# A change to a kernel

A Trainium2 kernel in Tile. Each change is traced through the code before it is run; then its result is given, and at the end why.

## The inputs

From the reference program:

~~~python
D_MODEL = 1024
BATCH = 1
SEQ = 256
DEPTH = 1
N_META = 16
BLOCK = 128
PAD_FRONT = BLOCK - N_META
HEAD_DIM = 64
FOX_HEADS = 8
SWA_Q_HEADS = 8
SWA_KV_HEADS = 2
WINDOW = 128
N_BUCKETS = 32
MAX_DISTANCE = 128
D_FF = 2816
EPS = 1e-6
NEG = -1e30
FORGET_BIAS_INIT = 2.0
FOX_W = FOX_HEADS * HEAD_DIM
SWA_QW = SWA_Q_HEADS * HEAD_DIM
SWA_KVW = SWA_KV_HEADS * HEAD_DIM
D_IN = 3 * FOX_W + FOX_HEADS + SWA_QW + 2 * SWA_KVW + 2 * D_MODEL
DEPTH_2 = 2
N_MIXERS = 2
N_A = (DEPTH_2 + 1) // 2
N_B = DEPTH_2 // 2
CHUNK = 128
A_WIDTH = D_MODEL
A_GROUPS = 8
A_GROUP_DIM = A_WIDTH // A_GROUPS
N_HEADS = 8
HEAD_DIM_2 = D_MODEL // N_HEADS // 2
V_HEAD_DIM = 2 * HEAD_DIM_2
QK_WIDTH = N_HEADS * 2 * HEAD_DIM_2
V_WIDTH = N_HEADS * V_HEAD_DIM
Q_BLOCK = 128
ROT_DIM = HEAD_DIM_2 // 4
ROPE_THETA = 500000.0
D_FF_2 = 4 * D_MODEL
PLE_DIM = 256
MAX_POS_OFFSET = 4096
RMS_EPS = 1e-6
LN_EPS = 1e-5
SUBLN_EPS = 1e-5
_drawn_inputs = setup_inputs
def setup_inputs(seed=0):
    out = dict(first_inputs(seed))
    for name, value in second_inputs(seed + 1).items():
        if name != "x":
            out[name + "_2"] = value
    return out
def setup_inputs(seed=0):
    import zlib
    import numpy as np
    out = dict(_drawn_inputs(seed))
    spreads = {}
    factors = {'forget_bias': 28.88,
     'fox_q_norm': 3.124,
     'fox_k_norm': 3.106,
     'swa_q_norm': 5.824,
     'swa_k_norm': 6.53,
     'swa_sinks': 8.0,
     'g_ple_pre_2': 4.957,
     'a_ln_g_2': 3.549,
     'a_ln_b_2': 7.77,
     'b_lam_q1_2': 8.0,
     'b_lam_k1_2': 4.471,
     'b_lam_q2_2': 8.0,
     'b_subln_g_2': 2.701,
     'ple_b_gate_2': 25.636}
    for name, (base, spread) in spreads.items():
        noise = np.random.default_rng([zlib.crc32(name.encode()), seed]).standard_normal(out[name].shape)
        drawn = base * np.exp(spread * noise) if base else spread * noise
        out[name] = __import__('jax').numpy.asarray(drawn.astype(out[name].dtype))
    for name, factor in factors.items():
        out[name] = (out[name] * factor).astype(out[name].dtype)
    return out
~~~

## The kernel

This version passes the check below. Parts that the changes do not touch are left out, as marked.

~~~python
import math
from collections import deque
from contextlib import ExitStack
import numpy as np
import concourse.bass as bass
import concourse.tile as tile
from concourse import mybir
from concourse._compat import with_exitstack
F32 = mybir.dt.float32
F32R = mybir.dt.float32r
I32 = mybir.dt.int32
ACT = mybir.ActivationFunctionType
ALU = mybir.AluOpType
PSUM = bass.MemoryType.PSUM
D = 1024
KD = 8
T = 272
M0 = 16
S = 256
FF = 22
FF2 = 32
NEG = -1e30
EPS = 1e-6
# ... lines 24 to 26 left out
OHL = OH0 + OH1
# ... lines 28 to 47 left out
CC = {"ident": 0, "ones": 128, "bones": 256, "mask": 258, "tril": 530, "invf": 658, "sgn": 659, "end": 660}
def _constants():
# ... lines 50 to 59 left out
    rot = 16
# ... lines 61 to 65 left out
    oh = np.zeros((33, OHL), np.float32)
# ... lines 67 to 80 left out
def kernel_body(ctx, tc, hT_in, w_in_all, par_in, cst_in, oh_in, tab_in, pT_in, pos_in,
                           ln_in, wsT_in, out, plan, upto=99):
    nc = tc.nc
    PEe, V, A, G = nc.tensor, nc.vector, nc.scalar, nc.gpsimd
    perm = ctx.enter_context(tc.tile_pool(name="perm", bufs=1))
    wst_p = ctx.enter_context(tc.tile_pool(name="wst", bufs=1))
    whl_p = ctx.enter_context(tc.tile_pool(name="whl", bufs=1))
    big = ctx.enter_context(tc.tile_pool(name="big", bufs=1))
    tmp = ctx.enter_context(tc.tile_pool(name="tmp", bufs=2))
    ps_p = ctx.enter_context(tc.tile_pool(name="ps", bufs=1, space=PSUM))
    drm = ctx.enter_context(tc.tile_pool(name="drm", bufs=1, space=bass.MemoryType.DRAM))
    LOOK, NST = 3, 4
# ... lines 93 to 113 stand in the diff
        prep_hi(st["u"] + 1)
        prep_lo(st["u"])
        st["u"] += 1
    def need(u):
        while st["u"] <= u + LOOK:
            ahead()
    side = []
    def start(gen):
        s = [0, gen, False]
        side.append(s)
        return s
# ... lines 125 to 155 left out
    def mm3(ps, wh, wl, xh, xl, first, last):
        PEe.matmul(ps, lhsT=wh, rhs=xh, start=first, stop=False)
        PEe.matmul(ps, lhsT=wh, rhs=xl, start=False, stop=False)
        PEe.matmul(ps, lhsT=wl, rhs=xh, start=False, stop=last)
    def mmps():
        return ps_p.tile([128, 512], F32, name="mm", tag="mm", bufs=4)
    def aux(tag):
        return ps_p.tile([128, 512], F32, name="x" + tag, tag="x" + tag, bufs=2 if tag == "o" else 1)
    def gemm(name, groups, K, rhs, ncol, evac):
        for g in groups:
            ps = [mmps() if i < 4 else aux("o") for i in range(len(g))]
            for k in range(K):
                xh, xl = rhs(k)
# ... lines 169 to 178 stand in the diff
        return tmp.tile(shape, dt, name=name, tag=name, bufs=bufs)
    def ta(shape, name):
        return tmp.tile(shape, F32, name=name, tag="ring", bufs=6)
    cst = perm.tile([128, CC["end"]], F32, name="cst")
    par = perm.tile([128, PC["end"]], F32, name="par")
    hT = perm.tile([128, KD, T], F32, name="hT")
    xt = {}
    def C(name, n, p=128):
        return cst[0:p, CC[name]:CC[name] + n]
# ... lines 188 to 207 stand in the diff
    G.memset(nhalf, -0.5)
    def split_x(src, gcol, hi, lo):
        A.activation(out=hi, in_=src, func=ACT.Copy, scale=gcol)
        V.scalar_tensor_tensor(out=lo, in0=src, scalar=gcol, in1=hi.bitcast(F32), op0=ALU.mult, op1=ALU.subtract)
    def split(src, hi, lo):
        A.activation(out=hi, in_=src, func=ACT.Copy)
        V.tensor_tensor(out=lo, in0=src, in1=hi.bitcast(F32), op=ALU.subtract)
    class Sq:
# ... lines 216 to 222 stand in the diff
            self.s.append(s)
            self.last = s
            self.n += 1
        def accum(self, i):
            if 0 < i < 7:
                V.tensor_tensor(out=self.acc, in0=self.acc, in1=self.s[i], op=ALU.add)
        def add(self, src):
            self.square(src)
            self.accum(self.n - 1)
# ... lines 232 to 259 stand in the diff
            A.activation(out=R[:, 0:ncol], in_=rp[:, 0:ncol], func=ACT.Copy)
            res["R"] = R
    def new_x():
        xt["h"] = big.tile([128, KD, T], F32R, name="xh", tag="xh")
        xt["l"] = big.tile([128, KD, T], F32R, name="xl", tag="xl")
    def xr(c0, ncol):
        h, l = xt["h"], xt["l"]
        return lambda k: (h[:, k, c0:c0 + ncol], l[:, k, c0:c0 + ncol])
    def resid(c0, gnext, sq):
        def f(m, ps):
            h = hT[:, m, c0:]
            V.scalar_tensor_tensor(out=h, in0=ps, scalar=0.5, in1=h, op0=ALU.mult, op1=ALU.add)
            split_x(h, P(gnext, m), xt["h"][:, m, c0:], xt["l"][:, m, c0:])
            sq.add(h)
        return f
    def finish(c0=M0):
        for k in range(KD):
            nc.sync.dma_start(out=out[k * 128:(k + 1) * 128, :], in_=hT[:, k, c0:c0 + S])
# ... lines 278 to 298 stand in the diff
        pend = {}
        def evac(m, ps):
            drain(rg)
# ... lines 302 to 318 stand in the diff
        sq2 = Sq(ncol)
        gemm(tag + "_w_out", [[m] for m in range(KD)], FF,
             lambda k: (ah[k // per][:, k % per], al[k // per][:, k % per]), ncol, resid(c0, gnext, sq2))
        return sq2
# ... lines 323 to 352 stand in the diff
    V.tensor_copy(out=idr, in_=ident[0:16, 0:16])
    sel = perm.tile([16, 1024], F32R, name="sel")
    V.tensor_copy(out=sel.rearrange("p (c j) -> p c j", j=64), in_=ident[0:16, 0:16].unsqueeze(2).to_broadcast([16, 16, 64]))
    gq = perm.tile([128, 2], F32, name="gq")
    V.tensor_scalar(out=gq[:, 0:1], in0=P("fox_q_norm"), scalar1=0.125, scalar2=None, op0=ALU.mult)
    V.tensor_scalar(out=gq[:, 1:2], in0=P("swa_q_norm"), scalar1=0.125, scalar2=None, op0=ALU.mult)
    nsink = perm.tile([128, 8], F32, name="nsink")
    V.tensor_scalar(out=nsink, in0=P("swa_sinks", 0, 8), scalar1=-1.0, scalar2=None, op0=ALU.mult)
# ... lines 361 to 367 stand in the diff
        kn = s0[:, 0:1088].rearrange("p (k t) -> p k t", k=4)
        kbn = s0[:, 1088:1360]
        vbn = s0[:, 1360:1744].rearrange("p (k t) -> p k t", k=3)
        qn = slot(1, [128, 4, T], F32, "qn")
        vn = slot(2, [128, 3, 512], F32, "vn")
        gate = [slot(3, [128, 8, S], F32, "ga"), slot(4, [128, 8, S], F32, "gb")]
        of = slot(5, [128, 2, 4, S], F32R, "of")
        osw = slot(6, [128, 2, 4, S], F32R, "osw")
        sb = [slot(7, [128, 4, 416], F32, "sb"), big.tile([128, 4, 416], F32, name="sbf", tag="f")]
        qbn = big.tile([128, 4, T], F32, name="qbn", tag="ep")
        hnk = big.tile([16, 4, T], F32R, name="hnk", tag="pT")
        nck = hnk[0:8, 2:4]
        def evac_R(ps, out):
            V.tensor_tensor(out=out, in0=ps, in1=res["R"][:, T - ps.shape[1]:], op=ALU.mult)
        class HeadNorm:
            def __init__(self):
                self.dst, self.g, self.sp = [], [], None
            def add(self, ps, dst, gcol):
                drain(rg)
                evac_R(ps, dst)
                s = ta([128, T], "hsq")
                A.activation(out=s, in_=dst, func=ACT.Square)
                self.dst.append(dst)
                self.g.append(gcol)
                return start(self.stat(len(self.dst) - 1, s))
            def stat(self, i, s):
                yield 3 + 2 * (i % 4)
                if self.sp is None:
                    self.sp = aux("s")
                for b, (c0, n) in enumerate(TOK3):
                    o = self.rows * b + 2 * i
                    PEe.matmul(self.sp[0:n, o:o + 2], lhsT=s[:, c0:c0 + n], rhs=C("bones", 2), start=True, stop=True)
            def gen(self):
# ... lines 401 to 413 left out
                for i, (dst, g) in enumerate(zip(self.dst, self.g)):
                    pb = aux("o")
# ... lines 416 to 422 left out
        pend = []
        gemm("wk", [[0, 1, 2, 3]], KD, x, T, lambda m, ps: pend.append(hn.add(ps, kn[:, m], P("fox_k_norm"))))
        gemm("wq", [[m] for m in range(4)], KD, x, T, lambda m, ps: pend.append(hn.add(ps, qn[:, m], gq[:, 0:1])))
        for j in range(2):
            d, o = sb[j], ebr.offset + 4 * j * OHL
            for dst, off, step, n in ((d[:, :, 0:144], 127, 8 * OHL - 1, 144), (d[:, :, 144:160], 0, 8 * OHL, 16),
                                      (d[:, :, 160:416], OH0 + 127, 8 * OHL - 1, 256)):
                nc.sync.dma_start(out=dst, in_=bass.AP(ebr.tensor, o + off, [[step, 128], [OHL, 4], [1, n]]))
        pf = mmps()
        for k in range(KD):
            xh, xl = x(k)
            mm3(pf[0:8, 0:T], wfa[:, 0, 8 * k:8 * k + 8], wfa[:, 1, 8 * k:8 * k + 8], xh, xl, k == 0, k == KD - 1)
# ... lines 435 to 453 stand in the diff
        gemm("wqb", [[m] for m in range(4)], KD, x, T, lambda m, ps: pend.append(hn2.add(ps, qbn[:, m], gq[:, 1:2])))
        gemm("wkb", [[0]], KD, x, T, lambda m, ps: pend.append(hn2.add(ps, kbn, P("swa_k_norm"))))
        def v_gen(raw, dst, c0):
            yield 3
            pv = aux("t")
            for b, (t0, n) in enumerate(TOK3):
                PEe.transpose(pv[0:n, 128 * b:128 * b + 128], raw[:, t0:t0 + n], ident)
            A.activation(out=dst[:, 0:2, c0:c0 + 128], in_=pv[:, 0:256].rearrange("p (b c) -> p b c", b=2), func=ACT.Copy)
            A.activation(out=dst[0:16, 2, c0:c0 + 128], in_=pv[0:16, 256:384], func=ACT.Copy)
        def evac_v(dst):
            def f(m, ps):
                raw = big.tile([128, T], F32, name="raw", tag="sin" if m % 2 else "cos")
                evac_R(ps, raw)
                start(v_gen(raw, dst, 128 * m))
# ... lines 468 to 476 left out
        for h in range(8):
            r = slice(64 * (h % 2), 64 * (h % 2) + 64)
            heads.append((h, r, qn[r, h // 2], kn[r, h // 2], vn[:, :, 64 * h:64 * h + 64], None, of, h // 2, h % 2))
        for t in range(4):
            for j in range(2):
                r = slice(64 * j, 64 * j + 64)
                heads.append((t + 4 * j, r, qbn[r, t], kbn[r, :], vbn[:, :, 64 * j:64 * j + 64],
                              sb[j][:, t], osw, t, j))
        hs = {}
# ... lines 486 to 492 stand in the diff
                fb = ta([128, 416], "fb")
                V.tensor_tensor(out=fb[:, 0:144], in0=pb[:, 0:144], in1=C("mask", 272)[:, 128:272], op=ALU.add)
                V.tensor_tensor(out=fb[:, 144:416], in0=pb[:, 0:272], in1=C("mask", 272), op=ALU.add)
            else:
                fb = bias
            sc = aux("s")
            PEe.matmul(sc[:, 0:144], lhsT=q[:, 16:144], rhs=k[:, 0:144], start=True, stop=True)
            PEe.matmul(sc[:, 144:416], lhsT=q[:, 144:272], rhs=k, start=True, stop=True)
            n = ta([128, 418], "ns")
            p = ta([128, 418], "pr")
            mx = tt([128, 8], "mx")
            w = 0 if bias is None else 1
            if w:
                for c0 in (144, 417):
                    G.tensor_copy(out=n[:, c0:c0 + 1], in_=nsink[:, h:h + 1])
            for b, (o0, s0_, l) in enumerate(((0, 0, 144), (145, 144, 272))):
                V.tensor_tensor_reduce(out=n[:, o0:o0 + l], in0=sc[:, s0_:s0_ + l], in1=fb[:, s0_:s0_ + l], scale=-1.0,
                                       scalar=nsink[:, h:h + 1] if w else 3e38, op0=ALU.add, op1=ALU.min,
# ... lines 511 to 516 stand in the diff
                                op0=ALU.mult)
            hs[i] = p
        def at_c(i):
            j = heads[i][8]
            p = hs[i]
            if j == 0:
                hs["o"] = aux("o")
            po = hs["o"]
            pt = aux("t")
            PEe.transpose(pt[:, 0:128], p[:, 0:128], ident)
# ... lines 527 to 535 left out
        def at_e(i):
            h, r, q, k, v, bias, o, t, j = heads[i]
            pt, pc, po = hs.pop(i)
            o0, o1 = po[r, 0:128], po[r, 128:256]
            PEe.matmul(o0, lhsT=v[:, 0], rhs=pt[:, 0:128], start=True, stop=False)
            PEe.matmul(o0, lhsT=v[0:16, 1], rhs=pc[:, 0:128], start=False, stop=True)
            PEe.matmul(o1, lhsT=v[:, 0], rhs=pt[:, 128:256], start=True, stop=False)
            PEe.matmul(o1, lhsT=v[:, 1], rhs=pt[:, 256:384], start=False, stop=False)
            PEe.matmul(o1, lhsT=v[0:16, 2], rhs=pc[:, 128:256], start=False, stop=True)
            if j:
                split(po[:, 0:256], o[:, 0, t], o[:, 1, t])
# ... lines 547 to 560 stand in the diff
                t = tt([128, T], "t")[:, 0:S]
                evac_R(ps, t)
                A.activation(out=gate[g][:, m], in_=t, func=ACT.Tanh, scale=0.5)
            return f
        gemm("wga", [[m] for m in range(KD)], KD, xs, S, evac_gate(0))
        gemm("wgb", [[m] for m in range(KD)], KD, xs, S, evac_gate(1))
        yh = slot(0, [128, KD, S], F32R, "yh")
        yl = slot(1, [128, KD, S], F32R, "yl")
        yf = slot(2, [128, KD, S], F32, "yf")
# ... lines 570 to 581 left out
        sq2 = Sq(S)
        gemm("w_out", [[0, 1, 2, 3], [4], [5], [6], [7]], KD, lambda k: (yh[:, k], yl[:, k]), S, resid(M0, gnext, sq2))
        return sq2
    sq = mixer(sq, "ffn2_norm")
# ... lines 586 to 588 left out
    def late_loads():
        w = big.tile([128, 2, KD, 128], F32, name="wsb", tag="slot3")
        g = slot(7, [128, 2, D], F32, "lnb")
        G.dma_start(out=w[:, 0], in_=wsT_in.rearrange("p (g t) -> p g t", g=KD))
        G.dma_start(out=w[:, 1], in_=bass.AP(ln_in.tensor, ln_in.offset + 2 * D, [[0, 128], [128, KD], [1, 128]]))
        G.dma_start(out=g, in_=bass.AP(ln_in.tensor, ln_in.offset, [[0, 128], [D, 2], [1, D]]))
        V.tensor_tensor(out=w[:, 0], in0=w[:, 0], in1=C("tril", 128).unsqueeze(1).to_broadcast([128, KD, 128]), op=ALU.mult)
        pi = big.tile([128, S], I32, name="posi", tag="sin")
        G.dma_start(out=pi, in_=bass.AP(pos_in.tensor, pos_in.offset, [[0, 128], [1, S]]))
        late["pos"] = pi
        late["ws"], late["bs"], late["ln"] = w[:, 0], w[:, 1], g
    sq = swiglu("ffn2", S, sq, ("g_mix_pre", 0), late_loads)
    if upto == 3:
        return finish()
    FIRST4 = [[0, 1, 2, 3]] + [[m] for m in range(4, KD)]
# ... lines 604 to 637 stand in the diff
                    sq2.accum(i)
                    if m in (3, 5, 7):
                        ahead()
            return sq2
    def proj_tokens(name, m0, evac, rg):
        h, l = xt["h"], xt["l"]
        ps = {(f, b): mmps() for f in range(2) for b in range(2)}
        for k in range(KD):
# ... lines 646 to 653 left out
        drain(rg)
# ... lines 655 to 657 left out
    pl = {}
    def ple_load(i):
        raw = big.tile([128, 2, S], F32, name="praw", tag="praw")
        G.dma_start(out=raw, in_=pT_in[:, i * 2 * S:(i + 1) * 2 * S].rearrange("p (k t) -> p k t", k=2))
        pl["p"] = big.tile([128, 2, 2, S], F32R, name="pT", tag="pT")
        split(raw, pl["p"][:, 0], pl["p"][:, 1])
        pl["e"] = big.tile([128, KD, S], F32, name="ep", tag="ep")
    def ple_proj(i, ms):
        def evac(m, ps):
# ... lines 667 to 706 stand in the diff
        yl = slot(4, [128, KD, S], F32R, "gyl")
        ws, bs, ln = late["ws"], late["bs"], late["ln"]
        def evac_v(b, f, ps):
            A.activation(out=v[:, b, 512 * f:512 * f + 512], in_=ps, func=ACT.Gelu_apprx_tanh, scale=res["r"][:, b:b + 1])
        proj_tokens("a_w_in", 8, evac_v, rg)
        def layernorm():
            yield 2
            for b in range(2):
                st6 = tt([128, 2, 6], "bst")
# ... lines 716 to 721 left out
                yield 3
                V.tensor_scalar(out=v[:, b], in0=v[:, b], scalar1=mv[:, 0:1], scalar2=mv[:, 2:3], op0=ALU.subtract, op1=ALU.mult)
                yield 3
                V.tensor_tensor(out=v[:, b], in0=v[:, b], in1=ln[:, 0], op=ALU.mult)
                yield 3
                V.tensor_tensor(out=v[:, b], in0=v[:, b], in1=ln[:, 1], op=ALU.add)
                yield 3
        lg = start(layernorm())
        def spatial(g):
# ... lines 731 to 737 stand in the diff
            split(t, yh[:, g], yl[:, g])
        def evac_u(m, ps):
            t = tt([128, T], "t")[:, 0:S]
            V.tensor_tensor(out=t, in0=ps, in1=res["R"][:, 0:S], op=ALU.mult)
            A.activation(out=u[:, m], in_=t, func=ACT.Gelu_apprx_tanh)
            if m >= 5:
                drain(lg)
                spatial(m - 5)
# ... lines 746 to 755 stand in the diff
    def rotary_tables():
        pi = late["pos"]
        a, n, t = ta([128, S], "ra"), ta([128, S], "rn"), ta([128, S], "rt")
        yield 6
        V.tensor_copy(out=a, in_=pi)
        cos = big.tile([128, S], F32, name="cos", tag="cos")
        sin = big.tile([128, S], F32, name="sin", tag="sin")
        V.tensor_scalar(out=a, in0=a, scalar1=C("invf", 1), scalar2=None, op0=ALU.mult)
        V.tensor_scalar(out=n, in0=a, scalar1=1.0 / (2 * math.pi), scalar2=12582912.0, op0=ALU.mult, op1=ALU.add)
        V.tensor_scalar(out=n, in0=n, scalar1=12582912.0, scalar2=None, op0=ALU.subtract)
# ... lines 766 to 771 left out
        V.tensor_scalar(out=a, in0=a, scalar1=3.1415925, scalar2=-3.1415925, op0=ALU.min, op1=ALU.max)
        yield 6
        A.activation(out=sin, in_=a, func=ACT.Sin)
        A.activation(out=t, in_=a, func=ACT.Sin, scale=0.5)
        yield 6
        V.tensor_tensor(out=t, in0=t, in1=t, op=ALU.mult)
        V.tensor_scalar(out=cos, in0=t, scalar1=-2.0, scalar2=1.0, op0=ALU.mult, op1=ALU.add)
        V.tensor_scalar(out=sin, in0=sin, scalar1=C("sgn", 1), scalar2=None, op0=ALU.mult)
        rot["c"], rot["s"] = cos, sin
    sq = sqrelu(0, sq, lambda: start(rotary_tables()))
    if upto == 5:
        return finish()
    sq = ple(0, sq, ("g_mix_pre", 1))
# ... lines 785 to 791 stand in the diff
        def evac_v(b, f, ps):
            A.activation(out=v[:, b, 512 * f:512 * f + 512], in_=ps, func=ACT.Copy, scale=res["r"][:, b:b + 1])
        proj_tokens("qkv", 16, evac_v, rg)
        R = res["R"][:, 0:S]
        rc, rs = rot["c"], rot["s"]
        V.tensor_tensor(out=rc, in0=rc, in1=R, op=ALU.mult)
        V.tensor_tensor(out=rs, in0=rs, in1=R, op=ALU.mult)
        swap = list(range(8, 16)) + list(range(8)) + list(range(16, 32))
        def dt(i, shape, name):
            return big.tile(shape, F32, name=name, tag=f"slot{i}")
# ... lines 802 to 813 left out
        def head(h):
# ... lines 815 to 817 left out
            mx = tt([128, 16], "dmx")
            sc = [aux("s"), aux("t")]
            pr = []
            for c in range(2):
                r = slice(64 * c, 64 * c + 64)
                PEe.matmul(sc[c][:, 0:128], lhsT=q[r, 0:128], rhs=k[r, 0:128], start=True, stop=True)
                PEe.matmul(sc[c][:, 128:384], lhsT=q[r, 128:256], rhs=k[r, :], start=True, stop=True)
            for c in range(2):
                n = w[:, 512:896]
                p = w[:, 896 + 384 * c:1280 + 384 * c]
                for b, (c0, l, mk) in enumerate(((0, 128, C("mask", 272)[:, 144:272]), (128, 256, C("mask", 272)[:, 16:272]))):
                    i = 2 * b + c
                    V.tensor_tensor_reduce(out=n[:, c0:c0 + l], in0=sc[c][:, c0:c0 + l], in1=mk, scale=-0.125, scalar=3e38,
                                           op0=ALU.add, op1=ALU.min, accum_out=mx[:, i:i + 1])
# ... lines 832 to 844 stand in the diff
            at = pr[1]
            A.activation(out=at, in_=pt[:, 0:384], func=ACT.Copy)
            yield 3
            po = aux("o")
            vh = lambda b: v[:, b, 128 * h:128 * h + 128]
# ... lines 850 to 856 stand in the diff
            V.tensor_scalar(out=mx[:, 12:14], in0=mx[:, 12:14], scalar1=1.0 / 128, scalar2=1e-5, op0=ALU.mult, op1=ALU.add)
            G.tensor_tensor(out=mx[:, 12:14], in0=mx[:, 12:14], in1=nhalf[:, 0:2], op=ALU.pow)
            for b in range(2):
                A.activation(out=o[:, 128 * b:128 * b + 128], in_=po[:, 128 * b:128 * b + 128], func=ACT.Copy,
                             scale=mx[:, 12 + b:13 + b])
            yield 6
            for b in range(2):
                PEe.transpose(po[:, 256 + 128 * b:384 + 128 * b], o[:, 128 * b:128 * b + 128], ident)
            split_x(po[:, 256:512], rot["g"], oh_[:, h], ol_[:, h])
# ... lines 866 to 876 stand in the diff
    sq = sqrelu(1, sq, lambda: None)
    if upto == 8:
        return finish()
    ple(1, sq, None)
def _pack(inputs, plan, n_units):
    w = {}
    f = lambda n: np.asarray(inputs[n])
    w["ffn1_w_in"], w["ffn1_w_out"] = f("ffn1_w_in")[0], f("ffn1_w_out")[0]
# ... lines 885 to 922 left out
    hT = h.T.reshape(8, 128, T).transpose(1, 0, 2).reshape(128, 8 * T)
# ... lines 924 to 926 left out
    cst, oh = _constants()
# ... lines 928 to 949 left out
~~~

## The check

Each version is built for the chip and then run in the instruction-level simulator with its race detector on. The run must end, and the outputs must be finite and agree with the reference within bounds. A version can fail by a data race, a semaphore race, a deadlock, NaN or inf, wrong values, a read of memory that it has not written, or a refusal by the build. The simulator fills memory that was never written with NaN and refuses most reads of bytes that still belong to an earlier tile. Tile gives a tile its slot at its first write; tiles of one tag take their slots in the order in which the code first writes them, while other ready work may be reordered; a deadlock over slots is found when the kernel is built.

## Change 1, to the kernel above

~~~diff
--- before.py
+++ after.py
@@ -93,21 +93,27 @@
     n_units = (w_in_all.shape[0] // 128)
     st = {"u": 0, "b": 0}
     stage, whi, wlo = {}, {}, {}
-    def load(u):
+    def parts(n):
+        return [slice(i * 1024 // n, (i + 1) * 1024 // n) for i in range(n)]
+    def load(u, n=1):
         if u >= n_units:
             return
         t = wst_p.tile([128, 1024], F32, name="ws", tag="ws", bufs=NST)
-        nc.sync.dma_start(out=t, in_=w_in_all[u * 128:(u + 1) * 128, :])
+        for c in parts(n):
+            nc.sync.dma_start(out=t[:, c], in_=w_in_all[u * 128:(u + 1) * 128, c])
         stage[u] = t
-    def prep_hi(u):
+    def prep_hi(u, n=1):
         if u < n_units:
             h = whl_p.tile([128, 1024], F32R, name="wh", tag="wh", bufs=LOOK + 3)
-            A.activation(out=h, in_=stage[u], func=ACT.Copy)
+            for c in parts(n):
+                A.activation(out=h[:, c], in_=stage[u][:, c], func=ACT.Copy)
             whi[u] = h
-    def prep_lo(u):
+    def prep_lo(u, n=1):
         if u < n_units:
             l = whl_p.tile([128, 1024], F32R, name="wl", tag="wl", bufs=LOOK + 2)
-            V.tensor_tensor(out=l, in0=stage.pop(u), in1=whi[u].bitcast(F32), op=ALU.subtract)
+            s = stage.pop(u)
+            for c in parts(n):
+                V.tensor_tensor(out=l[:, c], in0=s[:, c], in1=whi[u][:, c].bitcast(F32), op=ALU.subtract)
             wlo[u] = l
             load(u + NST)
     def ahead():
@@ -169,10 +175,11 @@
                 for i, m in enumerate(g):
                     wh, wl = block(name, k, m)
                     mm3(ps[i][:, 0:ncol], wh, wl, xh, xl, k == 0, k == K - 1)
-            rest = [evac(m, ps[i][:, 0:ncol]) for i, m in enumerate(g)]
-            for f in rest:
-                if callable(f):
-                    f()
+            stages = [evac(m, ps[i][:, 0:ncol]) or [] for i, m in enumerate(g)]
+            for j in range(max(len(x) for x in stages)):
+                for x in stages:
+                    if j < len(x):
+                        x[j]()
     def slot(i, shape, dt, name):
         return big.tile(shape, dt, name=name, tag=f"slot{i}")
     def tt(shape, name, dt=F32, bufs=2):
@@ -188,20 +195,16 @@
     def P(name, j=0, n=1, p=128):
         return par[0:p, PC[name] + j:PC[name] + j + n]
     hv = hT_in.rearrange("p (k t) -> p k t", k=KD)
+    nc.sync.dma_start(out=hT[:, 0:2], in_=hv[:, 0:2])
     nc.scalar.dma_start(out=par, in_=par_in)
-    nc.sync.dma_start(out=hT[:, 0:2], in_=hv[:, 0:2])
-    load(0)
-    nc.scalar.dma_start(out=hT[:, 2:4], in_=hv[:, 2:4])
+    load(0, 2)
+    nc.sync.dma_start(out=hT[:, 2:4], in_=hv[:, 2:4])
     load(1)
-    nc.scalar.dma_start(out=hT[:, 4:8], in_=hv[:, 4:8])
-    for u in range(2, NST):
+    nc.sync.dma_start(out=hT[:, 4:8], in_=hv[:, 4:8])
+    load(2)
+    nc.sync.dma_start(out=cst, in_=cst_in)
+    for u in range(3, NST):
         load(u)
-    nc.gpsimd.dma_start(out=cst, in_=cst_in)
-    oh = big.tile([33, OHL], F32, name="oh", tag="f")
-    tab = tmp.tile([33, 8], F32, name="tab", tag="tab", bufs=1)
-    nc.gpsimd.memset(tab[32:33, :], NEG)
-    nc.gpsimd.dma_start(out=oh, in_=oh_in)
-    nc.gpsimd.dma_start(out=tab[0:32, :], in_=tab_in)
     ident = C("ident", 128)
     ones = C("ones", 128)
     nhalf = perm.tile([128, 32], F32, name="nhalf")
@@ -216,7 +219,7 @@
         def __init__(self, ncol):
             self.n, self.ncol, self.s = 0, ncol, []
         def square(self, src):
-            s = tt([128, self.ncol], "acc" if self.n == 0 else "sq", bufs=2)
+            s = tt([128, self.ncol], "acc" if self.n == 0 else "sq", bufs=2 if self.n == 0 else 4)
             A.activation(out=s, in_=src, func=ACT.Square)
             if self.n == 0:
                 self.acc = s
@@ -232,28 +235,27 @@
     res = {}
     def norm_gen(sq, ncol, eps, waits, copy=True):
         toks = TOK3 if ncol == T else TOK2
-        nb = len(toks)
         if waits[0]:
             yield waits[0]
-        sp = aux("t")
+        st = [aux("t"), aux("s")] + ([aux("o")] if ncol == T else [])
         for b, (c0, n) in enumerate(toks):
-            PEe.matmul(sp[0:n, b:b + 1], lhsT=sq.acc[:, c0:c0 + n], rhs=ones[:, 0:1], start=True, stop=False)
-            PEe.matmul(sp[0:n, b:b + 1], lhsT=sq.last[:, c0:c0 + n], rhs=ones[:, 0:1], start=False, stop=True)
-        r = tt([128, 4], "r")
-        V.tensor_scalar(out=r[:, 0:2], in0=sp[:, 0:2], scalar1=1.0 / D, scalar2=eps, op0=ALU.mult, op1=ALU.add)
-        G.tensor_tensor(out=r[:, 0:2], in0=r[:, 0:2], in1=nhalf[:, 0:2], op=ALU.pow)
-        if nb == 3:
-            V.tensor_scalar(out=r[0:16, 2:3], in0=sp[0:16, 2:3], scalar1=1.0 / D, scalar2=eps, op0=ALU.mult, op1=ALU.add)
-            G.tensor_tensor(out=r[0:16, 2:3], in0=r[0:16, 2:3], in1=nhalf[0:16, 0:1], op=ALU.pow)
-        dg = ta([128, 3, 128], "dg")
-        for b, (c0, n) in enumerate(toks):
-            V.tensor_scalar(out=dg[0:n, b, 0:n], in0=ident[0:n, 0:n], scalar1=r[0:n, b:b + 1], scalar2=None, op0=ALU.mult)
-        res["r"] = r
+            PEe.matmul(st[b][0:n, 0:1], lhsT=sq.acc[:, c0:c0 + n], rhs=ones[:, 0:1], start=True, stop=False)
         if waits[1]:
             yield waits[1]
+        r = tt([128, 4], "r")
+        for b, (c0, n) in enumerate(toks):
+            PEe.matmul(st[b][0:n, 0:1], lhsT=sq.last[:, c0:c0 + n], rhs=ones[:, 0:1], start=False, stop=True)
+        for b, (c0, n) in enumerate(toks):
+            V.tensor_scalar(out=r[0:n, b:b + 1], in0=st[b][0:n, 0:1], scalar1=1.0 / D, scalar2=eps, op0=ALU.mult, op1=ALU.add)
+        G.tensor_tensor(out=r[:, 0:2], in0=r[:, 0:2], in1=nhalf[:, 0:2], op=ALU.pow)
+        if ncol == T:
+            G.tensor_tensor(out=r[0:16, 2:3], in0=r[0:16, 2:3], in1=nhalf[0:16, 0:1], op=ALU.pow)
+        res["r"] = r
+        if waits[2]:
+            yield waits[2]
         rp = aux("t")
         for b, (c0, n) in enumerate(toks):
-            PEe.matmul(rp[:, c0:c0 + n], lhsT=ones[0:n, :], rhs=dg[0:n, b, 0:n], start=True, stop=True)
+            PEe.matmul(rp[:, c0:c0 + n], lhsT=r[0:n, b:b + 1].to_broadcast([n, 128]), rhs=ident[0:n, 0:n], start=True, stop=True)
         res["Rp"] = rp
         if copy:
             R = tt([128, T], "R")
@@ -278,21 +280,26 @@
     sch = ctx.enter_context(tc.manual_schedule())
     new_x()
     sq = Sq(T)
-    for k in range(KD):
+    def first_x(k):
         split_x(hT[:, k], P("ffn1_norm", k), xt["h"][:, k], xt["l"][:, k])
+    first_x(0)
+    prep_hi(0, 2)
+    prep_lo(0, 2)
+    first_x(1)
+    st["u"] = 1
+    for k in range(2, KD):
+        first_x(k)
+        sq.add(hT[:, k - 2])
         if k % 2:
-            if k == 1:
-                prep_hi(0)
-            if k // 2 + 1 <= LOOK:
-                prep_hi(k // 2 + 1)
+            prep_hi(k // 2)
             if k // 2 < LOOK:
                 prep_lo(k // 2)
                 st["u"] += 1
-    for k in range(KD):
+    for k in range(KD - 2, KD):
         sq.add(hT[:, k])
     def swiglu(tag, ncol, sq, gnext, after):
         c0 = T - ncol
-        rg = start(norm_gen(sq, ncol, EPS, (12, 8)))
+        rg = start(norm_gen(sq, ncol, EPS, (42, 1, 4)))
         per = 7 if ncol == T else 8
         ah = [slot(i, [128, per, ncol], F32R, "ah") for i in range((FF + per - 1) // per)]
         al = [slot(4 + i, [128, per, ncol], F32R, "al") for i in range((FF + per - 1) // per)]
@@ -302,17 +309,14 @@
             R = res["R"][:, 0:ncol]
             t = ta([128, T], "t")[:, 0:ncol]
             V.tensor_tensor(out=t, in0=ps, in1=R, op=ALU.mult)
-            def rest():
-                if m < FF:
-                    s = tt([128, T], "s")[:, 0:ncol]
-                    A.activation(out=s, in_=t, func=ACT.Silu)
-                    pend[m] = s
-                else:
-                    j = m - FF
-                    V.tensor_tensor(out=t, in0=t, in1=pend.pop(j), op=ALU.mult)
-                    split(t, ah[j // per][:, j % per], al[j // per][:, j % per])
-            return rest
-        gemm(tag + "_w_in", [[0, FF, 1, FF + 1]] + [[m] for j in range(2, FF) for m in (j, FF + j)],
+            if m < FF:
+                pend[m] = t
+                return [lambda: A.activation(out=t, in_=t, func=ACT.Silu)]
+            j = m - FF
+            def product():
+                V.tensor_tensor(out=t, in0=t, in1=pend.pop(j), op=ALU.mult)
+            return [lambda: None, product, lambda: split(t, ah[j // per][:, j % per], al[j // per][:, j % per])]
+        gemm(tag + "_w_in", [[0, FF, 1, FF + 1, 2, FF + 2]] + [[m] for j in range(3, FF) for m in (j, FF + j)],
              KD, xr(c0, ncol), ncol, evac)
         after()
         new_x()
@@ -323,30 +327,35 @@
     ebd = drm.tile([8, OHL], F32, name="ebd")
     ebr = drm.tile([128, 8 * OHL], F32, name="ebr")
     def bias_vectors():
+        oh = big.tile([33, OHL], F32, name="oh", tag="f")
+        tab = tmp.tile([33, 8], F32, name="tab", tag="tab", bufs=1)
+        G.memset(tab[32:33, :], NEG)
+        G.dma_start(out=oh, in_=oh_in)
+        G.dma_start(out=tab[0:32, :], in_=tab_in)
+        lq = tt([64, 2], "lq", bufs=1)
+        V.tensor_tensor(out=lq, in0=P("lam_q", 0, 2, 64), in1=P("lam_k", 0, 2, 64), op=ALU.mult)
+        yield 24
         e = big.tile([8, OHL], F32, name="eb", tag="ep")
         for c0, n in ((0, OH0), (OH0, OH1)):
             ps = aux("t")
             PEe.matmul(ps[0:8, 0:n], lhsT=tab, rhs=oh[:, c0:c0 + n], start=True, stop=True)
             A.activation(out=e[:, c0:c0 + n], in_=ps[0:8, 0:n], func=ACT.Copy)
+            yield 3
         G.dma_start(out=ebd, in_=e)
         G.dma_start(out=ebr, in_=bass.AP(ebd.tensor, ebd.offset, [[0, 128], [1, 8 * OHL]]))
-    rot = {}
-    def lam_gain():
-        lq = tt([64, 2], "lq", bufs=1)
-        V.tensor_tensor(out=lq, in0=P("lam_q", 0, 2, 64), in1=P("lam_k", 0, 2, 64), op=ALU.mult)
         ps = aux("t")
         PEe.matmul(ps[:, 0:2], lhsT=ones[0:64, :], rhs=lq, start=True, stop=True)
+        yield 3
         le = tt([128, 2], "le", bufs=1)
         A.activation(out=le, in_=ps[:, 0:2], func=ACT.Exp)
+        yield 8
         lam = perm.tile([128, 2], F32, name="lam")
         V.tensor_tensor(out=lam[:, 0:1], in0=le[:, 0:1], in1=le[:, 1:2], op=ALU.subtract)
         V.tensor_scalar(out=lam[:, 0:1], in0=lam[:, 0:1], scalar1=LAMBDA_INIT, scalar2=None, op0=ALU.add)
         V.tensor_scalar(out=lam[:, 1:2], in0=P("subln_g"), scalar1=1.0 - LAMBDA_INIT, scalar2=None, op0=ALU.mult)
         rot["lam"], rot["g"] = lam[:, 0:1], lam[:, 1:2]
-    def early():
-        bias_vectors()
-        lam_gain()
-    sq = swiglu("ffn1", T, sq, "mix_norm", early)
+    rot = {}
+    sq = swiglu("ffn1", T, sq, "mix_norm", lambda: start(bias_vectors()))
     if upto == 1:
         return finish()
     idr = perm.tile([16, 16], F32R, name="idr")
@@ -361,7 +370,7 @@
     wfa = perm.tile([128, 2, 64], F32R, name="wfa")
     split(P("w_fa", 0, 64), wfa[:, 0], wfa[:, 1])
     def mixer(sq, gnext):
-        rg = start(norm_gen(sq, T, EPS, (14, 6)))
+        rg = start(norm_gen(sq, T, EPS, (24, 2, 5)))
         x = xr(0, T)
         xs = xr(M0, S)
         s0 = big.tile([128, 1744], F32, name="s0", tag="slot0")
@@ -435,19 +444,25 @@
         for g in pend:
             drain(g)
         hg = start(hn.gen())
-        z = ta([8, T], "fz")
-        V.tensor_tensor(out=z, in0=pf[0:8, 0:T], in1=res["R"][0:8, :], op=ALU.mult)
-        V.tensor_scalar(out=z, in0=z, scalar1=P("forget_bias", 0, 1, 8), scalar2=None, op0=ALU.add)
-        e = ta([8, T], "fe")
-        V.scalar_tensor_tensor(out=e, in0=z, scalar=-1.0, in1=z, op0=ALU.mult, op1=ALU.min)
-        A.activation(out=e, in_=e, func=ACT.Exp)
-        V.tensor_scalar(out=e, in0=e, scalar1=1.0, scalar2=None, op0=ALU.add)
-        A.activation(out=e, in_=e, func=ACT.Ln)
-        V.scalar_tensor_tensor(out=e, in0=z, scalar=0.0, in1=e, op0=ALU.min, op1=ALU.subtract)
-        c = ta([8, T], "fc")
-        V.tensor_tensor_scan(out=c, data0=ones[0:8, 0:1].to_broadcast([8, T]), data1=e, initial=0.0, op0=ALU.mult, op1=ALU.add)
-        V.tensor_scalar(out=c, in0=c, scalar1=-1.0, scalar2=None, op0=ALU.mult)
-        split(c, nck[:, 0], nck[:, 1])
+        def forget():
+            z = ta([8, T], "fz")
+            V.tensor_tensor(out=z, in0=pf[0:8, 0:T], in1=res["R"][0:8, :], op=ALU.mult)
+            V.tensor_scalar(out=z, in0=z, scalar1=P("forget_bias", 0, 1, 8), scalar2=None, op0=ALU.add)
+            e = ta([8, T], "fe")
+            V.scalar_tensor_tensor(out=e, in0=z, scalar=-1.0, in1=z, op0=ALU.mult, op1=ALU.min)
+            yield 2
+            A.activation(out=e, in_=e, func=ACT.Exp)
+            yield 2
+            V.tensor_scalar(out=e, in0=e, scalar1=1.0, scalar2=None, op0=ALU.add)
+            A.activation(out=e, in_=e, func=ACT.Ln)
+            yield 2
+            V.scalar_tensor_tensor(out=e, in0=z, scalar=0.0, in1=e, op0=ALU.min, op1=ALU.subtract)
+            c = ta([8, T], "fc")
+            V.tensor_tensor_scan(out=c, data0=ones[0:8, 0:1].to_broadcast([8, T]), data1=e, initial=0.0, op0=ALU.mult, op1=ALU.add)
+            yield 2
+            V.tensor_scalar(out=c, in0=c, scalar1=-1.0, scalar2=None, op0=ALU.mult)
+            split(c, nck[:, 0], nck[:, 1])
+        start(forget())
         hn2 = HeadNorm()
         hn2.rows = 10
         pend = []
@@ -486,7 +501,7 @@
         def at_a(i):
             h, r, q, k, v, bias, o, t, j = heads[i]
             if bias is None:
-                pb = aux("t")
+                pb = mmps()
                 e8 = idr[0:8, h:h + 1].to_broadcast([8, 128])
                 PEe.matmul(pb[:, 0:T], lhsT=e8, rhs=nck[:, 0], start=True, stop=False)
                 PEe.matmul(pb[:, 0:T], lhsT=e8, rhs=nck[:, 1], start=False, stop=True)
@@ -511,6 +526,9 @@
                                        accum_out=mx[:, b:b + 1])
                 A.activation(out=p[:, o0:o0 + l + w], in_=n[:, o0:o0 + l + w], func=ACT.Exp, scale=-1.0,
                              bias=mx[:, b:b + 1], accum_out=mx[:, 2 + b:3 + b])
+            hs[i] = (p, mx)
+        def at_b(i):
+            p, mx = hs[i]
             V.reciprocal(out=mx[:, 4:6], in_=mx[:, 2:4])
             for b, (o0, l) in enumerate(((0, 144), (145, 272))):
                 V.tensor_scalar(out=p[:, o0:o0 + l], in0=p[:, o0:o0 + l], scalar1=mx[:, 4 + b:5 + b], scalar2=None,
@@ -547,14 +565,17 @@
         def attn_gen():
             at_a(0)
             yield 4
+            at_b(0)
             for i in range(16):
                 if i < 15:
                     at_a(i + 1)
                     yield 2
                 at_c(i)
                 yield 3
+                if i < 15:
+                    at_b(i + 1)
                 at_e(i)
-                yield 2
+                yield 3
         ag = start(attn_gen())
         def evac_gate(g):
             def f(m, ps):
@@ -604,34 +625,38 @@
     FIRST6 = [[0, 1, 2, 3, 4, 5]] + [[m] for m in range(6, KD)]
     hs_ = hT[:, :, M0:]
     class Post:
-        def __init__(self):
+        def __init__(self, gpost):
+            self.g = gpost
             self.f = big.tile([128, KD, S], F32, name="f", tag="f")
             self.sq = Sq(S)
         def evac(self, m, ps):
             self.sq.add(ps)
-            A.activation(out=self.f[:, m], in_=ps, func=ACT.Copy)
-        def finish(self, gpost, gnext, filler=None):
-            rg = start(norm_gen(self.sq, S, EPS, (3, 4) if filler else (0, 0), False))
+            A.activation(out=self.f[:, m], in_=ps, func=ACT.Copy, scale=P(self.g, m))
+        def finish(self, gnext, filler=None):
+            rg = start(norm_gen(self.sq, S, EPS, (1, 2, 3) if filler else (0, 0, 0), False))
             if filler:
                 filler()
             drain(rg)
             R = res["Rp"][:, 0:S]
-            sq2 = None
-            if gnext:
-                new_x()
-                sq2 = Sq(S)
+            if not gnext:
+                for m in range(0, KD, 2):
+                    t = slot(m // 2, [128, 2, S], F32, "t2")
+                    h = hs_[:, m:m + 2]
+                    V.tensor_tensor(out=t, in0=self.f[:, m:m + 2], in1=R.unsqueeze(1).to_broadcast([128, 2, S]), op=ALU.mult)
+                    V.tensor_tensor(out=h, in0=h, in1=t, op=ALU.add)
+                    nc.sync.dma_start(out=out[m * 128:(m + 2) * 128, :].rearrange("(a p) t -> p a t", p=128), in_=h)
+                return None
+            new_x()
+            sq2 = Sq(S)
             for m in range(KD + 1):
                 if m < KD:
                     t = tt([128, T], "t")[:, 0:S]
                     h = hs_[:, m]
-                    V.scalar_tensor_tensor(out=t, in0=self.f[:, m], scalar=P(gpost, m), in1=R, op0=ALU.mult, op1=ALU.mult)
+                    V.tensor_tensor(out=t, in0=self.f[:, m], in1=R, op=ALU.mult)
                     V.tensor_tensor(out=h, in0=h, in1=t, op=ALU.add)
-                    if gnext:
-                        A.activation(out=xt["h"][:, m, M0:], in_=h, func=ACT.Copy, scale=P(gnext, m))
-                        sq2.square(h)
-                    else:
-                        nc.sync.dma_start(out=out[m * 128:(m + 1) * 128, :], in_=h)
-                if gnext and m:
+                    A.activation(out=xt["h"][:, m, M0:], in_=h, func=ACT.Copy, scale=P(gnext, m))
+                    sq2.square(h)
+                if m:
                     i = m - 1
                     V.scalar_tensor_tensor(out=xt["l"][:, i, M0:], in0=hs_[:, i], scalar=P(gnext, i),
                                            in1=xt["h"][:, i, M0:].bitcast(F32), op0=ALU.mult, op1=ALU.subtract)
@@ -667,40 +692,38 @@
             A.activation(out=pl["e"][:, m], in_=ps, func=ACT.Copy)
         gemm(("proj", i), [[m] for m in ms], 2, lambda k: (pl["p"][:, 0, k], pl["p"][:, 1, k]), S, evac)
     def ple(i, sq, gnext):
-        rg = start(norm_gen(sq, S, EPS, (43, 5)))
-        po = Post()
+        rg = start(norm_gen(sq, S, EPS, (29, 1, 4)))
+        po = Post(("g_ple_post", i))
         def evac(m, ps):
             drain(rg)
             t = ta([128, T], "t")[:, 0:S]
             V.tensor_tensor(out=t, in0=ps, in1=res["R"][:, 0:S], op=ALU.mult)
-            def rest():
-                s = tt([128, T], "s")[:, 0:S]
-                A.activation(out=s, in_=t, func=ACT.Sigmoid, bias=P(("ple_b_gate", i), m))
-                V.tensor_tensor(out=po.f[:, m], in0=s, in1=pl["e"][:, m], op=ALU.mult)
-                po.sq.add(po.f[:, m])
-            return rest
-        gemm(("pgate", i), FIRST6, KD, xr(M0, S), S, evac)
-        return po.finish(("g_ple_post", i), gnext)
+            def product():
+                V.tensor_tensor(out=t, in0=t, in1=pl["e"][:, m], op=ALU.mult)
+                po.sq.square(t)
+            def keep():
+                A.activation(out=po.f[:, m], in_=t, func=ACT.Copy, scale=P(("g_ple_post", i), m))
+                po.sq.accum(m)
+            return [lambda: A.activation(out=t, in_=t, func=ACT.Sigmoid, bias=P(("ple_b_gate", i), m)), product, keep]
+        gemm(("pgate", i), FIRST4, KD, xr(M0, S), S, evac)
+        return po.finish(gnext)
     def sqrelu(i, sq, after):
-        rg = start(norm_gen(sq, S, EPS, (43, 5)))
+        rg = start(norm_gen(sq, S, EPS, (43, 1, 4)))
         ah = [slot(j, [128, 8, S], F32R, "rh") for j in range(4)]
         al = [slot(4 + j, [128, 8, S], F32R, "rl") for j in range(4)]
         def evac(m, ps):
             drain(rg)
             t = ta([128, T], "t")[:, 0:S]
             V.scalar_tensor_tensor(out=t, in0=ps, scalar=0.0, in1=res["R"][:, 0:S], op0=ALU.max, op1=ALU.mult)
-            def rest():
-                s = tt([128, T], "s")[:, 0:S]
-                A.activation(out=s, in_=t, func=ACT.Square)
-                split(s, ah[m // 8][:, m % 8], al[m // 8][:, m % 8])
-            return rest
+            return [lambda: A.activation(out=t, in_=t, func=ACT.Square),
+                    lambda: split(t, ah[m // 8][:, m % 8], al[m // 8][:, m % 8])]
         gemm(("up", i), [[0, 1, 2, 3, 4, 5]] + [[m] for m in range(6, FF2)], KD, xr(M0, S), S, evac)
         after()
-        po = Post()
+        po = Post(("g_ffn_post", i))
         gemm(("down", i), [[m] for m in range(KD)], FF2, lambda k: (ah[k // 8][:, k % 8], al[k // 8][:, k % 8]), S, po.evac)
-        return po.finish(("g_ffn_post", i), ("g_ple_pre", i), lambda: ple_proj(i, range(4, 8)))
+        return po.finish(("g_ple_pre", i), lambda: ple_proj(i, range(4, 8)))
     def gmlp(sq):
-        rg = start(norm_gen(sq, S, EPS, (15, 2)))
+        rg = start(norm_gen(sq, S, EPS, (15, 1, 1)))
         v = slot(1, [128, 2, D], F32, "gv")
         u = slot(0, [128, KD, S], F32, "gu")
         yh = slot(2, [128, KD, S], F32R, "gyh")
@@ -731,7 +754,7 @@
             ps = aux("o")
             for b in range(2):
                 PEe.matmul(ps[:, 128 * b:128 * b + 128], lhsT=v[:, b, 128 * g:128 * g + 128], rhs=ws[:, g], start=True, stop=True)
-            t = tt([128, T], "s")[:, 0:S]
+            t = ta([128, T], "s")[:, 0:S]
             V.tensor_tensor(out=t.rearrange("p (b c) -> p b c", b=2), in0=ps[:, 0:S].rearrange("p (b c) -> p b c", b=2),
                             in1=bs[:, g].unsqueeze(1).to_broadcast([128, 2, 128]), op=ALU.add)
             V.tensor_tensor(out=t, in0=t, in1=u[:, g], op=ALU.mult)
@@ -746,10 +769,10 @@
         gemm("a_w_in", [[m] for m in range(KD)], KD, xr(M0, S), S, evac_u)
         for g in range(3, KD):
             spatial(g)
-        po = Post()
+        po = Post(("g_mix_post", 0))
         gemm("a_w_out", FIRST4, KD, lambda k: (yh[:, k], yl[:, k]), S, po.evac)
         ple_load(0)
-        return po.finish(("g_mix_post", 0), ("g_ffn_pre", 0), lambda: ple_proj(0, range(4)))
+        return po.finish(("g_ffn_pre", 0), lambda: ple_proj(0, range(4)))
     sq = gmlp(sq)
     if upto == 4:
         return finish()
@@ -785,7 +808,7 @@
     if upto == 6:
         return finish()
     def diff(sq):
-        rg = start(norm_gen(sq, S, EPS, (15, 2)))
+        rg = start(norm_gen(sq, S, EPS, (15, 1, 1)))
         v = slot(0, [128, 2, D], F32, "dv")
         oh_ = slot(1, [128, KD, S], F32R, "doh")
         ol_ = slot(2, [128, KD, S], F32R, "dol")
@@ -832,13 +855,16 @@
                     A.activation(out=p[:, c0:c0 + l], in_=n[:, c0:c0 + l], func=ACT.Exp, scale=-1.0, bias=mx[:, i:i + 1],
                                  accum_out=mx[:, 4 + i:5 + i])
                 pr.append(p)
+            yield 6
             V.reciprocal(out=mx[:, 8:12], in_=mx[:, 4:8])
+            V.tensor_scalar(out=mx[:, 8:12].rearrange("p (b c) -> p b c", c=2)[:, :, 1], in0=mx[:, 8:12].rearrange("p (b c) -> p b c", c=2)[:, :, 1],
+                            scalar1=rot["lam"], scalar2=None, op0=ALU.mult)
             for b, (c0, l) in enumerate(((0, 128), (128, 256))):
-                V.tensor_scalar(out=pr[1][:, c0:c0 + l], in0=pr[1][:, c0:c0 + l], scalar1=mx[:, 9 + 2 * b:10 + 2 * b],
-                                scalar2=rot["lam"], op0=ALU.mult, op1=ALU.mult)
+                A.activation(out=pr[1][:, c0:c0 + l], in_=pr[1][:, c0:c0 + l], func=ACT.Copy, scale=mx[:, 9 + 2 * b:10 + 2 * b])
+            for b, (c0, l) in enumerate(((0, 128), (128, 256))):
                 V.scalar_tensor_tensor(out=pr[0][:, c0:c0 + l], in0=pr[0][:, c0:c0 + l], scalar=mx[:, 8 + 2 * b:9 + 2 * b],
                                        in1=pr[1][:, c0:c0 + l], op0=ALU.mult, op1=ALU.subtract)
-            yield 10
+            yield 5
             pt = aux("o")
             for j in range(3):
                 PEe.transpose(pt[:, 128 * j:128 * j + 128], pr[0][:, 128 * j:128 * j + 128], ident)
@@ -850,7 +876,7 @@
             PEe.matmul(po[:, 0:128], lhsT=at[:, 0:128], rhs=vh(0), start=True, stop=True)
             PEe.matmul(po[:, 128:256], lhsT=at[:, 128:256], rhs=vh(0), start=True, stop=False)
             PEe.matmul(po[:, 128:256], lhsT=at[:, 256:384], rhs=vh(1), start=False, stop=True)
-            o = tt([128, T], "s")[:, 0:S]
+            o = ta([128, T], "s")[:, 0:S]
             for b in range(2):
                 A.activation(out=o[:, 128 * b:128 * b + 128], in_=po[:, 128 * b:128 * b + 128], func=ACT.Square,
                              accum_out=mx[:, 12 + b:13 + b])
@@ -866,11 +892,11 @@
         for h in range(KD):
             gemm("qkv", [[h], [8 + h]], KD, xr(M0, S), S, evac_qk)
             start(head(h))
-        po = Post()
+        po = Post(("g_mix_post", 1))
         ple_load(1)
         gemm("w_o", FIRST4, KD, lambda k: (oh_[:, k], ol_[:, k]), S, po.evac)
         drain()
-        return po.finish(("g_mix_post", 1), ("g_ffn_pre", 1), lambda: ple_proj(1, range(4)))
+        return po.finish(("g_ffn_pre", 1), lambda: ple_proj(1, range(4)))
     sq = diff(sq)
     if upto == 7:
         return finish()
~~~

### Trace

1. The hunks in order.
- Load and prep: `load`, `prep_hi` and `prep_lo` gain column parts; tags `ws`, `wh`, `wl`.
- `gemm`: evac now returns a list of stages, run in rounds.
- Start loads: reordered; `cst` moves to the sync queue; `oh`/`tab` move out.
- `Sq`: tag `sq` gets 4 buffers.
- `norm_gen`: one PSUM tile per token block, `t`, `s` and, for ncol == T, `o`; three waits; `dg` replaced by a broadcast lhsT.
- First x: squares interleaved with the preps.
- `swiglu`: first group grows from 4 to 6; SiLU in place in the ring.
- `bias_vectors` and `lam_gain` become one generator; tags `f`, `ep`, `t`.
- `mixer`: new waits (24, 2, 5); `forget` becomes a generator; `pb` moves to `mm`; `at_b` is split off.
- `Post`: gain folded into `f`; last output written in pairs through slots 0 to 3.
- `ple`, `sqrelu`, `gmlp`, `diff`: stage lists, waits, ring temporaries.

2. Load and prep. `parts(2)` gives slices 0:512 and 512:1024, `parts(1)` gives 0:1024. Every column of `ws`, `wh` and `wl` is written before it is read, and `s = stage.pop(u)` holds the tile. Counts at the start: unit 0 gets hi and lo, `st["u"] = 1`. k=3 gives hi 1, lo 1, u=2. k=5 gives hi 2, lo 2, u=3. k=7 gives hi 3 only, because 3 < LOOK is false. The old loop also ended with hi 0 to 3, lo 0 to 2 and u=3. Closed.

3. First squares. `first_x(k)` runs for all eight k. `sq.add` takes k-2 for k = 2..7, that is 0..5, then 6 and 7. `accum` adds indices 1 to 6 to `acc`; index 7 stays in `last`. Four `sq` buffers cover `last`. Closed.

4. Gemm rounds. With lists of length 1 (SiLU) and 3, `max` is 3 and each `j < len(x)` guard holds. For `swiglu`, round 0 runs SiLU on gate rows, round 1 multiplies by `pend.pop(j)`, round 2 splits. A single gate group `[m]` runs before `[FF + m]`, so `pend` is filled. Six `t` tiles in the first group fit six ring buffers. Evacs that return None become `[]`. One that returns `start(...)`, a 3-list, could matter: HeadNorm's `hn.add` returns it, but the lambda wraps it in `pend.append(...)`, which is None. Closed.

5. PSUM budget. `mm` has 4 buffers, `o` 2, `t` 1 and `s` 1, each one 2 KiB bank: 8 banks, the full PSUM. There is no spare bank for a seventh accumulating tile plus three statistics tiles.

6. `norm_gen` against the first group of `swiglu("ffn1", T, ...)`. The group is `[0, FF, 1, FF + 1, 2, FF + 2]`. `ps = [mmps() if i < 4 else aux("o") ...]` gives i = 0..3 the four `mm` buffers and i = 4, 5 both `o` buffers. All six are first written at k=0, in `mm3` with `first` true, and stay open until k=7: 48 blocks.

7. Question: which banks does the norm take meanwhile? `st = [aux("t"), aux("s")] + ([aux("o")] if ncol == T else [])`. Here ncol is T = 272, so `st[2]` is a third tile of tag `o`. Its first write is `PEe.matmul(st[b][0:n, 0:1], lhsT=sq.acc[...], ...)` at b=2, after `yield 42`. `ps[4]` is first written in the fifth block and `ps[5]` in the sixth. The lines that advance the generators are left out. Could the write of `st[2]` precede the fifth block? The yield asks for 42 steps. If a step is a block, the write falls late in the 48; if a step is a matmul, 42 of them are 14 blocks. If it never comes due, `drain(rg)` in the first evac runs it after all 48. In each of these cases `ps[4]` and `ps[5]` already hold both slots.

8. What frees `ps[4]`? Its only reader is the evac of m = 2: `V.tensor_tensor(out=t, in0=ps, in1=R, op=ALU.mult)`, with `R = res["R"][:, 0:ncol]` after `drain(rg)`. `ps[5]` is read the same way for m = FF + 2. `R` is written by `A.activation(out=R[:, 0:ncol], in_=rp[:, 0:ncol], ...)`. `rp` is a matmul over every block, b=2 included, with `lhsT=r[0:n, b:b + 1]`. `r[0:16, 2:3]` comes from `st[2]`.

9. So `st[2]` waits for the release of `ps[4]`; that release waits for a multiply by `R`; `R` waits for `rp`; `rp` waits for `r` column 2; and that waits for `st[2]`. A second edge closes it too: under `tc.manual_schedule()` TensorE issues its instructions in the order written, so the stalled matmul holds up the `rp` matmul behind it. No data order escapes this. The cycle does not depend on timing.

10. Does the old code share it? Its first group had four members, all on `mm`, and its statistics sat in one `aux("t")` tile. With ncol == S the new code uses only `t` and `s`, so `sqrelu`'s group of six on `mm` and `o` closes, as does `swiglu("ffn2", S, ...)`. In the mixer ncol is T, but `wk` is a group of four on `mm`, so `o` is free for `st[2]`. Only ffn1 combines both.

11. `norm_gen` otherwise. Each `st` column opens with start=True and closes with start=False in its own bank; within ffn1's first group nothing else uses `t` or `s`. `rp` takes `t` after `st[0]` has been read. The broadcast lhsT times identity gives r in each column, as `ones` times `dg` did. `r[:, 0:2]` is written on all 128 rows. Closed.

12. `bias_vectors`. `rot = {}` runs before the generator is started, and `oh` and `tab` are written by memset and DMA before the matmul reads them. The w_out gemm has 8 x 22 = 176 blocks, enough for 24 + 3 + 3 + 3 + 8 if a step is a block. Closed under that reading.

13. `forget`: waits total 8, with 32 `wqb` blocks behind them before the heads. `at_b` stores `hs[i] = p` before `at_c` reads it: `at_b(0)` before `at_c(0)`, and `at_b(i + 1)` before the next `at_c`. The `mx` pair holds heads i and i+1. The ring's use in left-out lines cannot be counted.

14. `Post`: `f` now carries the gain while the squares are taken from the unscaled `ps` or `t`, so f·R equals the old product. The last path writes rows (m..m+2)·128 with `(a p) t -> p a t`, matching `h` of [128, 2, S]. `diff` scales odd columns 9 and 11 by lam once and reads 9+2b. Closed.

15. Weighing. The one fault found is the slot cycle on tag `o` in ffn1, the first gemm of the kernel, certain on every order in which the 42-step wait outlasts four blocks. Building should find that the third `o` tile cannot get a slot. The forecast is a deadlock.

Verdict before the run: it deadlocks (chance of passing: 4 in 100).

### Result

The version deadlocked.

~~~text
DeadlockException: Deadlock detected!
Tile xo_338 (needed by I-341, InstMatmult from kernel.py::242) is waiting for a slot of tag 'xo' (without tag= or offset=, a tile's tag is its name) of pool 'ps' (bufs=2); all of that tag's slots are held by xo_172, xo_173.
Tile ws_404 (needed by I-405, InstDMACopy from kernel.py::103) is waiting for a slot of tag 'ws' (without tag= or offset=, a tile's tag is its name) of pool 'wst' (bufs=4); all of that tag's slots are held by ws_238, ws_268, ws_298, ws_328.
If the tiles on a line above must be live at the same time, raise bufs= for their tag or give some of them another tag.
  line 971, in kernel: nc, plan = _build([(a.shape, a.dtype) for a in arrs])
  line 965, in _build: with tile.TileContext(nc) as tc:
~~~

## Trying a fix

Steps 7 to 9 already found this fault. The message's `xo_338`, needed by I-341, is step 7's third statistics tile; `xo_172` and `xo_173` are `ps[4]` and `ps[5]`, filling `bufs=2`. The `ws_404` line, with four staging tiles held, shows the weight stream stopped as well.

~~~diff
--- before.py
+++ after.py
@@ -238,6 +238,7 @@
         if waits[0]:
             yield waits[0]
-        st = [aux("t"), aux("s")] + ([aux("o")] if ncol == T else [])
-        for b, (c0, n) in enumerate(toks):
+        sa, sb_ = aux("t"), aux("s")
+        st = [sa[:, 0:1], sb_[:, 0:1], sa[:, 1:2]]
+        for b, (c0, n) in enumerate(toks[:2]):
             PEe.matmul(st[b][0:n, 0:1], lhsT=sq.acc[:, c0:c0 + n], rhs=ones[:, 0:1], start=True, stop=False)
         if waits[1]:
@@ -245,4 +246,6 @@
         r = tt([128, 4], "r")
         for b, (c0, n) in enumerate(toks):
+            if b == 2:
+                PEe.matmul(st[b][0:n, 0:1], lhsT=sq.acc[:, c0:c0 + n], rhs=ones[:, 0:1], start=True, stop=False)
             PEe.matmul(st[b][0:n, 0:1], lhsT=sq.last[:, c0:c0 + n], rhs=ones[:, 0:1], start=False, stop=True)
         for b, (c0, n) in enumerate(toks):
~~~

The norm no longer asks for tag `o`, so six accumulators can stay open. Block 2 opens in column 1 of the `t` tile only after block 0's group there has closed; its start clears written-bits, not column 0's data, and the old single `sp` tile relied on the same order. Both reads follow all these matmuls. The remaining risk is a slot shortage that this one hid, in the ring around `forget` or attention, where lines are left out. A pass is likelier than not. Chance of passing: 73 in 100.

The patched version passed the check.

The run confirms that nothing else in the change stops the check; the patched version was not run on a chip. The patch cures the fault and keeps the group of six. It gives up only block 2's early matmul on `sq.acc`, which now follows `waits[1]`, in the mixer too.

## Why change 1 failed

The rule is in the code: tag `o` has two buffers, and a tile that needs a third waits until one is released. Before the change the first group of ffn1 had four members, all on `mm`, and the statistics shared one `t` tile, so the norm took no `o` tile. The Trainium skill's PSUM page says that a `first_mm` matmul clears the whole bank's bits on its quadrants, which is why block 2, opened with `start=True`, may share a bank only after the sum there has ended.

On a chip. The build stops while the instructions are being ordered, so no program exists and nothing reaches a chip.

The trace in hindsight. The forecast was right, and by the real cause. Steps 6 to 9 decided it. Step 10 rightly confines the fault to ffn1, since the mixer's `wk` group has four members and ffn2 has ncol == S. 48 blocks, 14 blocks for 42 matmuls, 176 blocks and the wait total of 8 all hold. Step 15 sets its bound too low: after four blocks neither `o` tile has been written, and by step 7 both slots are held only from the sixth block on, so the cycle as argued is certain for a wait that outlasts six blocks, not four. Steps 7 and 12 rested on the left-out lines that advance the generators. The message, with both slots held, settles the doubt of step 7. The ring count left open in step 13 lay in left-out lines; the patched version keeps that code and passes.

To carry over. When an accumulation group is widened onto a tag that a generator running beside it also uses, count the tag's buffers against all tiles live together. Then check whether releasing the group's tiles depends on the generator's result.
